# A change to a kernel

A Trainium2 kernel in Tile. Each change is traced through the code before it is run; then its result is given, and at the end why.

## The inputs

From the reference program:

~~~python
D_MODEL = 1024
BATCH = 1
SEQ = 512
DEPTH = 1
CONV_WIDTH_A = D_MODEL // 2
CONV_K = 3
N_HEADS = 8
HEAD_DIM = 64
N_KV_GROUPS = 2
HEADS_PER_GROUP = N_HEADS // N_KV_GROUPS
ATTN_WIDTH = N_HEADS * HEAD_DIM
KV_WIDTH = N_KV_GROUPS * HEAD_DIM
CMP_BLOCK = 32
CMP_STRIDE = 16
SEL_BLOCK = 64
N_SEL = 16
WINDOW = 512
Q_BLOCK = 128
N_NSA_BRANCH = 3
ROPE_THETA = 10000.0
D_FF = 2816
N_MERGE = 2
EPS = 1e-6
NEG = -1e30
FORCE = 1e9
SPLIT_SIZES = [CONV_WIDTH_A, CONV_WIDTH_A, CONV_WIDTH_A, ATTN_WIDTH] + [KV_WIDTH] * 6 + [N_NSA_BRANCH * N_HEADS, N_MERGE * D_MODEL]
IN_COLS = sum(SPLIT_SIZES)
kernel_name = "hybrid_shortconv_nsa_convffn_block"
_drawn_inputs = setup_inputs
def setup_inputs(seed: int = 0) -> dict:
    key = jax.random.key(seed)
    ks = jax.random.split(key, 24)
    L = DEPTH
    nrm = lambda k, shape, scale: jax.random.normal(k, shape, jnp.float32) * scale
    x = jax.random.normal(ks[0], (BATCH, SEQ, D_MODEL), jnp.float32)
    positions = (jnp.arange(SEQ, dtype=jnp.int32)[None, :] + jax.random.randint(ks[1], (BATCH, 1), 0, 1024, dtype=jnp.int32)).astype(jnp.int32)
    return {
        'x': x,
        'positions': positions,
        'norm1_g': 1.0 + nrm(ks[2], (L, D_MODEL), 0.02),
        'w_in': nrm(ks[3], (L, D_MODEL, IN_COLS), D_MODEL ** -0.5),
        'conv_a_w': nrm(ks[4], (L, CONV_K, CONV_WIDTH_A), CONV_K ** -0.5),
        'w_a_out': nrm(ks[5], (L, CONV_WIDTH_A, D_MODEL), CONV_WIDTH_A ** -0.5),
        'q_norm_g': 1.0 + nrm(ks[6], (L, HEAD_DIM), 0.02),
        'k_norm_g': 1.0 + nrm(ks[7], (L, N_NSA_BRANCH, HEAD_DIM), 0.02),
        'cmp_k_pe': nrm(ks[8], (L, CMP_BLOCK, HEAD_DIM), 0.1),
        'cmp_k_w1': nrm(ks[9], (L, CMP_BLOCK * HEAD_DIM, HEAD_DIM), (CMP_BLOCK * HEAD_DIM) ** -0.5),
        'cmp_k_w2': nrm(ks[10], (L, HEAD_DIM, HEAD_DIM), HEAD_DIM ** -0.5),
        'cmp_v_pe': nrm(ks[11], (L, CMP_BLOCK, HEAD_DIM), 0.1),
        'cmp_v_w1': nrm(ks[12], (L, CMP_BLOCK * HEAD_DIM, HEAD_DIM), (CMP_BLOCK * HEAD_DIM) ** -0.5),
        'cmp_v_w2': nrm(ks[13], (L, HEAD_DIM, HEAD_DIM), HEAD_DIM ** -0.5),
        'w_b_out': nrm(ks[14], (L, ATTN_WIDTH, D_MODEL), ATTN_WIDTH ** -0.5),
        'w_o': nrm(ks[15], (L, D_MODEL, D_MODEL), D_MODEL ** -0.5),
        'norm2_g': 1.0 + nrm(ks[16], (L, D_MODEL), 0.02),
        'w_ffn_in': nrm(ks[17], (L, D_MODEL, 2 * D_FF), D_MODEL ** -0.5),
        'ffn_conv_w': nrm(ks[18], (L, CONV_K, D_FF), CONV_K ** -0.5),
        'ffn_conv_b': nrm(ks[19], (L, D_FF), 0.02),
        'w_ffn_out': nrm(ks[20], (L, D_FF, D_MODEL), D_FF ** -0.5),
    }
def setup_inputs(seed=0):
    import zlib
    import numpy as np
    out = dict(_drawn_inputs(seed))
    spreads = {}
    factors = {'norm1_g': 2.953,
     'q_norm_g': 24.8,
     'k_norm_g': 24.663,
     'cmp_k_pe': 8.0,
     'cmp_v_pe': 30.57,
     'norm2_g': 13.837,
     'ffn_conv_b': 20.033}
    for name, (base, spread) in spreads.items():
        noise = np.random.default_rng([zlib.crc32(name.encode()), seed]).standard_normal(out[name].shape)
        drawn = base * np.exp(spread * noise) if base else spread * noise
        out[name] = __import__('jax').numpy.asarray(drawn.astype(out[name].dtype))
    for name, factor in factors.items():
        out[name] = (out[name] * factor).astype(out[name].dtype)
    return out
~~~

## The kernel

This version passes the check below.

~~~python
import math
from contextlib import ExitStack
import numpy as np
import concourse.bass as bass
import concourse.tile as tile
from concourse import mybir
from concourse._compat import with_exitstack
from concourse.masks import make_identity
F32 = mybir.dt.float32
F32R = mybir.dt.float32r
I32 = mybir.dt.int32
AF = mybir.ActivationFunctionType
ALU = mybir.AluOpType
AX = mybir.AxisListType
P = 128
D = 1024
S = 512
KD = D // P
NT = S // P
H = 8
G = 2
HG = H // G
HD = 64
HALF = HD // 2
CW = 512
ATT = H * HD
FF = 2816
NF = FF // P
CMPB = 32
STRIDE = 16
NC = S // STRIDE
EPS = 1e-6
NEG = -1e30
TWO_PI = 2.0 * math.pi
MAGIC = 12582912.0
C_Q = 512
C_V = C_Q + 256
C_G = C_V + 256
TOKC = C_G + 24
NW4 = 8
NWR = 3
NE = 3
NWU = 9
QT_ORDER = (0, 3, 2, 1)
NPT = 2
NF_T = 12
INV_FREQ = (10000.0 ** (-np.arange(HALF) / HALF)).astype(np.float32)
CH = ((0, 350), (350, 700), (700, TOKC))
G1, G2, CAW, FCW, FCB = 0, 8, 16, 28, 94
NPAR = 116
INV, GAIN, PE_, W2 = 0, 32, 288, 320
NPAR2 = 448
def _pieces(x, bits, n):
    out = []
    for _ in range(n - 1):
        e = math.floor(math.log2(abs(x)))
        q = 2.0 ** (e - bits + 1)
        c = math.floor(x / q) * q
        out.append(c)
        x -= c
    return out + [x]
@with_exitstack
def tile_block(ctx: ExitStack, tc: tile.TileContext, xT, pos, par, par2, w_tok, w_a3, w_gate, w_ao, w_bo, w_o,
               w_ff, w_dn, c_w1, out):
    nc = tc.nc
    sb = ctx.enter_context(tc.tile_pool(name="sb", bufs=1, side="left"))
    ps = ctx.enter_context(tc.tile_pool(name="ps", bufs=1, space=bass.MemoryType.PSUM))
    in_ctx = ExitStack()
    pa = in_ctx.enter_context(tc.tile_pool(name="pa", bufs=1, side="left"))
    at_ctx = ExitStack()
    pb = at_ctx.enter_context(tc.tile_pool(name="pb", bufs=1, side="right"))
    pr_ctx = ExitStack()
    pp = pr_ctx.enter_context(tc.tile_pool(name="pp", bufs=1, side="right"))
    def const(shape, name, dt=F32, pool=sb):
        return pool.tile(shape, dt, name=name, tag=name)
    def w_tmp(name, shape):
        t = pp.tile([P, TOKC], F32, name=name, tag="w4", bufs=NW4)
        v = t[:, :math.prod(shape)]
        if len(shape) == 2:
            v = v.rearrange("p (a b) -> p a b", a=shape[0])
        elif len(shape) == 3:
            v = v.rearrange("p (a b c) -> p a b c", a=shape[0], b=shape[1])
        return v
    def bank(tag, name, bufs):
        return ps.tile([P, 512], F32, name=name, tag=tag, bufs=bufs)
    def d_bank(name):
        return bank("d", name, 2)
    def s_bank(name):
        return bank("s", name, 3)
    def t_bank(name):
        return bank("t", name, 2)
    def o_bank(name):
        return bank("o", name, 1)
    def load_w(src, n, name, parts=1, pool=False):
        raw = sb.tile([P, TOKC], F32, name=f"wr_{name}", tag="wr", bufs=NWR)
        hi = sb.tile([P, TOKC], F32R, name=f"wh_{name}", tag="wh", bufs=2)
        lo = sb.tile([P, TOKC], F32R, name=f"wl_{name}", tag="wl", bufs=2)
        step = -(-n // parts)
        for a in range(0, n, step):
            b = min(n, a + step)
            nc.sync.dma_start(raw[:, a:b], src[:, a:b])
            nc.scalar.activation(hi[:, a:b], raw[:, a:b], AF.Copy)
            e = nc.gpsimd if pool else nc.vector
            e.tensor_sub(lo[:, a:b], raw[:, a:b], hi[:, a:b].bitcast(F32))
        return hi, lo
    ones = const([P, P], "ones")
    nc.gpsimd.memset(ones, 1.0)
    warm = const([P, 1], "warm")
    nc.scalar.activation(warm, ones[:, 0:1], AF.Exp)
    wu = d_bank("wu")
    for i in range(NWU):
        nc.tensor.matmul(wu[:, 0:P], ones, ones, start=True, stop=True)
    par_sb = const([P, NPAR], "par")
    nc.scalar.dma_start(par_sb, par)
    xg_h = const([P, KD, S], "xg_h", F32R, pa)
    xg_l = const([P, KD, S], "xg_l", F32R, pa)
    sq_sum = w_tmp("sq_sum", (S,))
    def tok_banks(rnd):
        return ([s_bank(f"pj_s{rnd}{i}") for i in range(3)] + [t_bank(f"pj_t{rnd}{i}") for i in range(2)] +
                [o_bank(f"pj_o{rnd}")])
    def tok_round(rnd, on_k=None):
        banks = tok_banks(rnd)
        for k in range(KD):
            if on_k:
                on_k(k)
            wh, wl = load_w(w_tok[k], TOKC, f"t{rnd}{k}", parts=3 if (rnd == 0 and k == 0) else 1)
            for j in range(2):
                tt = 2 * rnd + j
                ts_ = slice(tt * P, (tt + 1) * P)
                for c, (a, b) in enumerate(CH):
                    acc = banks[3 * j + c][:, :b - a]
                    nc.tensor.matmul(acc, xg_h[:, k, ts_], wh[:, a:b], start=k == 0, stop=False)
                    nc.tensor.matmul(acc, xg_l[:, k, ts_], wh[:, a:b], start=False, stop=False)
                    nc.tensor.matmul(acc, xg_h[:, k, ts_], wl[:, a:b], start=False, stop=k == KD - 1)
        return banks
    def prep_x(k):
        xr = w_tmp(f"xr{k}", (S,))
        nc.sync.dma_start(xr, xT[:, k, :])
        g = par_sb[:, G1 + k:G1 + k + 1]
        for c in ((slice(0, S // 2), slice(S // 2, S)) if k == 0 else (slice(0, S),)):
            nc.scalar.activation(xg_h[:, k, c], xr[:, c], AF.Copy, scale=g)
            nc.vector.scalar_tensor_tensor(xg_l[:, k, c], xr[:, c], g, xg_h[:, k, c].bitcast(F32),
                                           op0=ALU.mult, op1=ALU.subtract)
        if k == 0:
            nc.gpsimd.tensor_mul(sq_sum, xr, xr)
        else:
            sq = w_tmp(f"sq{k}", (S,))
            nc.scalar.activation(sq, xr, AF.Square)
            nc.gpsimd.tensor_add(sq_sum, sq_sum, sq)
    w1s = []
    for kv in range(2):
        w1s.append(w_tmp(f"w1_{kv}", (16, HD)))
    def on_k(k):
        prep_x(k)
        if k == 4:
            rotary_tables()
    pos_i = const([P, NT], "pos_i", I32, pp)
    nc.gpsimd.dma_start(pos_i, pos)
    par2_sb = const([P, NPAR2], "par2", F32, pp)
    nc.gpsimd.dma_start(par2_sb, par2)
    inv_sb = par2_sb[:, INV:INV + HALF]
    g_sb = par2_sb[:, GAIN:GAIN + 4 * HD].rearrange("p (a d) -> p a d", a=4)
    pe_sb = par2_sb[:, PE_:PE_ + 32].rearrange("p (a c) -> p a c", a=2)
    w2_sb = par2_sb[0:HD, W2:W2 + 2 * HD].rearrange("p (a c) -> p a c", a=2)
    tcos = const([P, 3, NT, HD], "tcos", F32, pp)
    tsin = const([P, 3, NT, HD], "tsin", F32, pp)
    def rotary_tables():
        pos_f = const([P, NT], "pos_f", F32, pp)
        nc.vector.tensor_copy(pos_f, pos_i)
        nc.vector.tensor_scalar(g_sb[:, 0], g_sb[:, 0], HD ** -0.5, None, op0=ALU.mult)
        ang = const([P, NT, HALF], "ang", F32, pp)
        n_t = const([P, NT, HALF], "n_t", F32, pp)
        sn = tsin[:, 2, :, HALF:]
        nc.gpsimd.tensor_tensor(ang, pos_f[:, :, None].to_broadcast([P, NT, HALF]),
                                inv_sb[:, None, :].to_broadcast([P, NT, HALF]), op=ALU.mult)
        nc.vector.tensor_scalar(n_t, ang, 1.0 / TWO_PI, MAGIC, op0=ALU.mult, op1=ALU.add)
        nc.vector.tensor_scalar(n_t, n_t, -MAGIC, None, op0=ALU.add)
        for c in _pieces(TWO_PI, 9, 4):
            nc.vector.scalar_tensor_tensor(ang, n_t, -c, ang, op0=ALU.mult, op1=ALU.add)
        nc.vector.tensor_scalar(ang, ang, 3.1415925, -3.1415925, op0=ALU.min, op1=ALU.max)
        hpi = const([P, 1], "hpi", F32, pp)
        nc.gpsimd.memset(hpi, math.pi / 2)
        nc.vector.scalar_tensor_tensor(n_t, ang, -1.0, ang, op0=ALU.mult, op1=ALU.max)
        nc.scalar.activation(sn, ang, AF.Sin)
        nc.scalar.activation(n_t, n_t, AF.Sin, bias=hpi, scale=-1.0)
        cs = n_t
        ns = ang
        nc.vector.tensor_scalar(ns, sn, -1.0, None, op0=ALU.mult)
        for i, gi in enumerate((0, 2, 3)):
            glo = g_sb[:, gi, None, 0:HALF].to_broadcast([P, NT, HALF])
            ghi = g_sb[:, gi, None, HALF:].to_broadcast([P, NT, HALF])
            nc.gpsimd.tensor_tensor(tcos[:, i, :, 0:HALF], cs, glo, op=ALU.mult)
            nc.gpsimd.tensor_tensor(tcos[:, i, :, HALF:], cs, ghi, op=ALU.mult)
            nc.gpsimd.tensor_tensor(tsin[:, i, :, 0:HALF], ns, ghi, op=ALU.mult)
            nc.gpsimd.tensor_tensor(tsin[:, i, :, HALF:], sn, glo, op=ALU.mult)
    banks0 = tok_round(0, on_k)
    for kv in range(2):
        nc.sync.dma_start(w1s[kv], c_w1[:, kv])
    ident = const([P, P], "ident")
    make_identity(nc, ident)
    causal = const([P, P], "causal", F32, pb)
    nc.gpsimd.memset(causal, 0.0)
    nc.gpsimd.affine_select(out=causal, in_=causal, compare_op=ALU.is_ge, fill=NEG, base=0,
                            pattern=[[-1, P]], channel_multiplier=1)
    cm_add = const([P, NT, NC], "cm_add", F32, pb)
    nc.gpsimd.memset(cm_add, 0.0)
    cm_one = const([P, NT, NC], "cm_one", F32, pb)
    nc.gpsimd.memset(cm_one, 1.0)
    for m, f in ((cm_add, NEG), (cm_one, 0.0)):
        nc.gpsimd.affine_select(out=m, in_=m, compare_op=ALU.is_ge, fill=f, base=-(CMPB - 1),
                                pattern=[[P, NT], [-STRIDE, NC]], channel_multiplier=1)
    mhalf = const([P, 12], "mhalf")
    nc.gpsimd.memset(mhalf, -0.5)
    def rsqrt(dst, src, n):
        nc.gpsimd.tensor_tensor(dst, src, mhalf[:, :n], op=ALU.pow)
    def row_scales(total, name, bank_of):
        pr = bank_of(f"pr_{name}")
        for t in range(NT):
            nc.tensor.matmul(pr[:, 2 * t:2 * t + 2], total[:, t * P:(t + 1) * P], ones[:, 0:2], start=True, stop=True)
        ms = sb.tile([P, NT], F32, name=f"ms_{name}", tag="ms")
        nc.vector.tensor_scalar(ms, pr[:, 0:2 * NT].rearrange("p (t two) -> p t two", two=2)[:, :, 0], 1.0 / D, EPS,
                                op0=ALU.mult, op1=ALU.add)
        r = sb.tile([P, NT], F32, name=f"r_{name}", tag=f"r_{name}")
        rsqrt(r, ms, NT)
        for t in range(NT):
            dg = sb.tile([P, P], F32, name=f"dg_{name}{t}", tag="dg", bufs=2)
            nc.vector.tensor_scalar(dg, ident, r[:, t:t + 1], None, op0=ALU.mult)
            nc.tensor.matmul(pr[:, t * P:(t + 1) * P], ones, dg, start=True, stop=True)
        rb = sb.tile([P, S], F32, name=f"rb_{name}", tag="rb")
        nc.scalar.activation(rb, pr, AF.Copy)
        return r, rb
    r1, r1b = row_scales(sq_sum, "n1", d_bank)
    r1sq = const([P, S], "r1sq", F32, pb)
    nc.gpsimd.tensor_mul(r1sq, r1b, r1b)
    def dense(acc, units, first=True, last=True):
        n = len(units)
        for i, (wh, wl, xh, xl) in enumerate(units):
            nc.tensor.matmul(acc, wh, xh, start=first and i == 0, stop=False)
            nc.tensor.matmul(acc, wl, xh, start=False, stop=False)
            nc.tensor.matmul(acc, wh, xl, start=False, stop=last and i == n - 1)
    def w_units(w, xh, xl, nk, k0=0, koff=0):
        wh, wl = w
        return [(wh[:, (koff + k) * P:(koff + k + 1) * P], wl[:, (koff + k) * P:(koff + k + 1) * P],
                 xh[:, k0 + k, :], xl[:, k0 + k, :]) for k in range(nk)]
    kHH = const([P, 4, NC + S], "kHH", F32R, pb)
    kL = const([P, 2, NC + S], "kL", F32R, pb)
    vc_t = const([HD, G, P], "vc_t", F32R, pb)
    kc2s = {}
    def compress_in(kv):
        U = S // 2 + 8
        w = load_w(w_a3[kv], D, f"kc{kv}")
        acc = d_bank(f"pkc{kv}")
        dense(acc, w_units(w, xg_h, xg_l, KD))
        kc2 = w_tmp(f"kc2_{kv}", (3, U))
        nc.gpsimd.memset(kc2, 0.0)
        nc.gpsimd.tensor_copy(kc2[:, 2, 0:16], pe_sb[:, kv])
        for g in range(G):
            for j in range(2):
                nc.vector.tensor_tensor(
                    kc2[j * HD:(j + 1) * HD, g, 0:S // 2],
                    acc[g * HD:(g + 1) * HD, :].rearrange("p (u two) -> p u two", two=2)[:, :, j],
                    r1b[g * HD:(g + 1) * HD, :].rearrange("p (u two) -> p u two", two=2)[:, :, j], op=ALU.mult)
        kc2s[kv] = kc2
    def compress(kv):
        kc2 = kc2s[kv]
        w1_sb = w1s[kv]
        ph = d_bank(f"ph{kv}")
        for kk in range(16):
            nc.tensor.matmul(ph[0:HD, 0:3 * NC], w1_sb[:, kk, :], kc2[:, :, kk:kk + 8 * (NC - 1) + 1:8],
                             start=kk == 0, stop=kk == 15)
        hb = pp.tile([HD, 3, 2 * NC], F32, name=f"hb{kv}", tag="hb")
        z, e, hid = (hb[:, i, :] for i in range(3))
        peb = pp.tile([HD, 1], F32, name=f"peb{kv}", tag="peb")
        nc.vector.tensor_copy(peb, ph[0:HD, 2 * NC:2 * NC + 1])
        nc.vector.tensor_scalar(z, ph[0:HD, 0:2 * NC], peb, None, op0=ALU.add)
        nc.scalar.activation(e, z, AF.Tanh, scale=0.5)
        nc.vector.tensor_scalar(e, e, 0.5, 0.5, op0=ALU.mult, op1=ALU.add)
        nc.vector.tensor_mul(hid, z, e)
        pc = d_bank(f"pc{kv}")
        if kv == 0:
            nc.tensor.matmul(pc[0:2 * NC, 0:HD], hid, w2_sb[:, kv, :], start=True, stop=True)
            kc = pp.tile([2 * NC, HD], F32, name="kcmp", tag="kcmp")
            nc.vector.tensor_copy(kc, pc[0:2 * NC, 0:HD])
            s_ = pp.tile([2 * NC, HD], F32, name="kcmp2", tag="kcmp2")
            ss = pp.tile([2 * NC, 2], F32, name="kss", tag="kss")
            nc.gpsimd.tensor_mul(s_, kc, kc)
            nc.vector.reduce_sum(ss[:, 0:1], s_, axis=AX.X)
            nc.vector.tensor_scalar(ss[:, 0:1], ss[:, 0:1], 1.0 / HD, EPS, op0=ALU.mult, op1=ALU.add)
            nc.gpsimd.tensor_tensor(ss[:, 1:2], ss[:, 0:1], mhalf[0:2 * NC, 0:1], op=ALU.pow)
            nc.vector.scalar_tensor_tensor(kc, kc, ss[:, 1:2], g_sb[0:2 * NC, 1, :], op0=ALU.mult, op1=ALU.mult)
            st = pp.tile([2 * NC, 2 * HD], F32R, name="kst", tag="kst")
            nc.vector.tensor_copy(st[:, 0:HD], kc)
            nc.vector.tensor_sub(st[:, HD:], kc, st[:, 0:HD].bitcast(F32))
            pt = d_bank("pkt")
            nc.tensor.transpose(pt[:, 0:2 * NC], st.bitcast(F32), ident[0:2 * NC, 0:2 * NC])
            for g in range(G):
                gs = slice(g * NC, (g + 1) * NC)
                nc.vector.tensor_copy(kHH[0:HD, g, 0:NC], pt[0:HD, gs])
                nc.vector.tensor_copy(kHH[HD:, g, 0:NC], pt[0:HD, gs])
                nc.vector.tensor_copy(kL[g * HD:(g + 1) * HD, 0, 0:NC], pt[HD:, gs])
        else:
            hd2 = pp.tile([HD, G, 2 * NC], F32, name="hd2", tag="hd2")
            for i in range(2):
                nc.vector.tensor_copy(hd2[:, :, i * NC:(i + 1) * NC], hid.rearrange("p (g n) -> p g n", g=G))
            for g in range(G):
                nc.tensor.matmul(pc[0:2 * NC, g * HD:(g + 1) * HD], hd2[:, g], w2_sb[:, kv, :], start=True, stop=True)
            for g in range(G):
                src = pc[0:2 * NC, g * HD:(g + 1) * HD]
                nc.vector.tensor_copy(vc_t[:, g, 0:HD], src)
                nc.vector.tensor_sub(vc_t[:, g, HD:], src, vc_t[:, g, 0:HD].bitcast(F32))
    v_t = const([P, NT, 4, P], "v_t", F32R, pb)
    gate_n = const([P, NT, 3 * H], "gate_n", F32, pb)
    qT = {}
    def evac(tt, banks):
        a = w_tmp(f"qkv{tt}", (TOKC,))
        for c, (lo, hi) in enumerate(CH):
            nc.scalar.activation(a[:, lo:hi], banks[c][:, :hi - lo], AF.Copy, scale=r1[:, tt:tt + 1])
        return a
    def qkv(tt, a, tp):
        qk = a[:, 0:C_V].rearrange("p (h d) -> p h d", d=HD)
        vv = a[:, C_V:C_G].rearrange("p (h d) -> p h d", d=HD)
        nc.scalar.activation(v_t[:, tt, :, 0:HD], vv, AF.Copy)
        nc.vector.tensor_sub(v_t[:, tt, :, HD:], vv, v_t[:, tt, :, 0:HD].bitcast(F32))
        gt = gate_n[:, tt, :]
        nc.scalar.activation(gt, a[:, C_G:TOKC], AF.Tanh, scale=0.5)
        nc.vector.tensor_scalar(gt, gt, 0.5, 0.5, op0=ALU.mult, op1=ALU.add)
        t2 = w_tmp(f"t2_{tt}", (12, HD))
        nc.scalar.activation(t2, qk, AF.Square)
        st = pp.tile([P, 2, 12], F32, name=f"qst{tt}", tag="qst", bufs=2)
        nc.vector.reduce_sum(st[:, 0], t2, axis=AX.X)
        nc.vector.tensor_scalar(st[:, 0], st[:, 0], 1.0 / HD, EPS, op0=ALU.mult, op1=ALU.add)
        rsqrt(st[:, 1], st[:, 0], 12)
        t1 = w_tmp(f"t1_{tt}", (12, HD))
        t2 = w_tmp(f"t2b_{tt}", (12, HD))
        k4 = lambda t: t[:, 8:12].rearrange("p (b g) d -> p b g d", b=2)
        bq = lambda tab, lo, hi: tab[:, 0, tt, None, lo:hi].to_broadcast([P, 8, hi - lo])
        bk = lambda tab, lo, hi: tab[:, 1:3, tt, None, lo:hi].to_broadcast([P, 2, 2, hi - lo])
        nc.vector.tensor_tensor(t1[:, 0:8], qk[:, 0:8], bq(tcos, 0, HD), op=ALU.mult)
        nc.vector.tensor_tensor(k4(t1), k4(qk), bk(tcos, 0, HD), op=ALU.mult)
        for o, i in ((0, HALF), (HALF, 0)):
            nc.gpsimd.tensor_tensor(t2[:, 0:8, o:o + HALF], qk[:, 0:8, i:i + HALF], bq(tsin, o, o + HALF),
                                    op=ALU.mult)
            nc.gpsimd.tensor_tensor(k4(t2)[:, :, :, o:o + HALF], k4(qk)[:, :, :, i:i + HALF],
                                    bk(tsin, o, o + HALF), op=ALU.mult)
        nc.vector.tensor_add(t1, t1, t2)
        nc.vector.tensor_tensor(t1, t1, st[:, 1, :, None].to_broadcast([P, 12, HD]), op=ALU.mult)
        spq = w_tmp(f"spq{tt}", (8, P))
        spk = w_tmp(f"spk{tt}", (4, P))
        both = lambda t: t.rearrange("p (b g) d -> p b g d", g=G)
        for g in range(G):
            hi, lo = slice(g * HD, (g + 1) * HD), slice((1 - g) * HD, (2 - g) * HD)
            for sp, src in ((spq[:, 4 * g:4 * g + 4], t1[:, 4 * g:4 * g + 4]),
                            (both(spk)[:, :, g], both(t1[:, 8:12])[:, :, g])):
                nc.scalar.activation(sp[:, :, hi].bitcast(F32R), src, AF.Copy)
                nc.vector.tensor_sub(sp[:, :, lo].bitcast(F32R), src, sp[:, :, hi])
        q = pb.tile([P, H, P], F32R, name=f"qT{tt}", tag="qT", bufs=NT)
        qT[tt] = q
        for b in range(3):
            pt = tp(f"pqt{tt}{b}")
            pv = pt.rearrange("p (h t) -> p h t", h=4)
            for i in range(4):
                src = spq[:, 4 * b + i, :] if b < 2 else spk[:, i, :]
                nc.tensor.transpose(pv[:, i, :], src, ident)
            if b < 2:
                nc.scalar.activation(q[:, 4 * b:4 * b + 4, :], pv, AF.Copy)
            else:
                ks = slice(NC + tt * P, NC + (tt + 1) * P)
                k2 = both(pv)
                for g in range(G):
                    hi, lo = slice(g * HD, (g + 1) * HD), slice((1 - g) * HD, (2 - g) * HD)
                    nc.vector.tensor_copy(both(kHH)[0:HD, :, g, ks], k2[hi, :, g])
                    nc.scalar.activation(both(kHH)[HD:, :, g, ks], k2[hi, :, g], AF.Copy)
                    nc.vector.tensor_copy(kL[hi, :, ks], k2[lo, :, g])
    yb_h = const([P, 4, S], "yb_h", F32R, pa)
    yb_l = const([P, 4, S], "yb_l", F32R, pa)
    def attend(pt_, g, qt):
        nk = (qt + 1) * P
        off = NC if qt < NT - 1 else 0
        q = qT[qt]
        hs = slice(g * HD, (g + 1) * HD)
        gates = gate_n[:, qt, g * HG * 3:(g + 1) * HG * 3].rearrange("p (h b) -> p h b", b=3)
        tag = f"{g}{qt}"
        def small(name, n, dt=F32):
            return pt_.tile([P, HG, n], dt, name=f"{name}{tag}", tag=name, bufs=2)
        def scores(w, i, br, a, b):
            h = g * HG + i
            nc.tensor.matmul(w, q[:, h, :], kHH[:, 2 * br + g, a:b], start=True, stop=False)
            nc.tensor.matmul(w, q[hs, h, :], kL[hs, br, a:b], start=False, stop=True)
        def scale_of(sums, br):
            nc.vector.reciprocal(sums, sums)
            nc.vector.tensor_mul(sums, sums, gates[:, :, br:br + 1])
        xc = small("xc", NC)
        if off == 0:
            pcm = t_bank(f"pcm{tag}").rearrange("p (h c) -> p h c", c=P)
            for i in range(HG):
                scores(pcm[:, i, 0:NC], i, 0, 0, NC)
            nc.vector.tensor_tensor(xc, pcm[:, :, 0:NC], cm_add[:, qt, None, :].to_broadcast([P, HG, NC]), op=ALU.add)
        acc = o_bank(f"po{tag}")
        for br in range(2):
            o = off if br == 0 else 0
            e = pt_.tile([P, HG, S], F32, name=f"e{tag}{br}", tag="e", bufs=NE)
            mx = small(f"mx{br}", 1)
            sums = small(f"sums{br}", 1)
            for i in range(HG):
                sc = s_bank(f"sc{tag}{i}{br}")
                scores(sc[:, 0:o + nk], i, br, NC - o, NC + nk)
                if o:
                    nc.vector.tensor_add(xc[:, i, :], sc[:, 0:NC], cm_add[:, qt, :])
                dg = sc[:, o + nk - P:o + nk]
                nc.vector.tensor_add(dg, dg, causal)
                nc.vector.tensor_reduce(mx[:, i], sc[:, o:o + nk], axis=AX.X, op=ALU.max, negate=True)
                nc.scalar.activation(e[:, i, 0:nk], sc[:, o:o + nk], AF.Exp, bias=mx[:, i], accum_out=sums[:, i])
            scale_of(sums, 1 + br)
            for i in range(HG):
                v = e[:, i, 0:nk]
                nc.scalar.activation(v, v, AF.Copy, scale=sums[:, i])
            if br == 0:
                mc = small("mc", 1)
                sc_ = small("sumc", 1)
                nc.vector.tensor_reduce(mc[:, :, 0], xc, axis=AX.X, op=ALU.max)
                nc.vector.tensor_tensor(xc, xc, mc.to_broadcast([P, HG, NC]), op=ALU.subtract)
                nc.scalar.activation(xc, xc, AF.Exp)
                nc.vector.reduce_sum(sc_[:, :, 0], xc, axis=AX.X)
                scale_of(sc_, 0)
                nc.gpsimd.tensor_tensor(xc, xc, cm_one[:, qt, None, :].to_broadcast([P, HG, NC]), op=ALU.mult)
                nc.gpsimd.tensor_tensor(xc, xc, sc_.to_broadcast([P, HG, NC]), op=ALU.mult)
                xs = small("xs", 2 * NC, F32R)
                nc.scalar.activation(xs[:, :, 0:NC], xc, AF.Copy)
                nc.vector.tensor_sub(xs[:, :, NC:], xc, xs[:, :, 0:NC].bitcast(F32))
                pt = t_bank(f"ptc{tag}")
                for i in range(HG):
                    nc.tensor.transpose(pt[0:2 * NC, i * P:(i + 1) * P], xs[:, i, :].bitcast(F32), ident)
                pc = pt_.tile([2 * NC, 512], F32R, name=f"pc{tag}", tag="pc", bufs=1)
                nc.scalar.activation(pc, pt[0:2 * NC, :], AF.Copy)
                nc.tensor.matmul(acc, vc_t[:, g, :], pc, start=True, stop=False)
            for kt in range(qt + 1):
                pt = t_bank(f"pt{tag}{kt}{br}")
                for i in range(HG):
                    nc.tensor.transpose(pt[:, i * P:(i + 1) * P], e[:, i, kt * P:(kt + 1) * P], ident)
                ph = pt_.tile([P, 512], F32R, name=f"ph{tag}{kt}{br}", tag="pth", bufs=NPT)
                pl = pt_.tile([P, 512], F32R, name=f"pl{tag}{kt}{br}", tag="ptl", bufs=NPT)
                nc.scalar.activation(ph, pt, AF.Copy)
                nc.vector.tensor_sub(pl, pt, ph.bitcast(F32))
                w = v_t[:, kt, 2 * br + g, :]
                nc.tensor.matmul(acc, w, ph, start=False, stop=False)
                nc.tensor.matmul(acc, w, pl, start=False, stop=kt == qt and br == 1)
        tmp = pt_.tile([HD, 512], F32, name=f"yt{tag}", tag="yt", bufs=1)
        nc.scalar.activation(tmp, acc[HD:, :], AF.Copy)
        yo = pt_.tile([P, 2, P], F32, name=f"yo{tag}", tag="yo", bufs=1)
        av = acc[0:HD, :].rearrange("p (a b t) -> p a b t", a=2, b=2)
        tv = tmp.rearrange("p (a b t) -> p a b t", a=2, b=2)
        for b in range(2):
            nc.vector.tensor_add(yo[b * HD:(b + 1) * HD], av[:, :, b], tv[:, :, b])
        dst = (slice(None), slice(2 * g, 2 * g + 2), slice(qt * P, (qt + 1) * P))
        nc.scalar.activation(yb_h[dst], yo, AF.Copy)
        nc.gpsimd.tensor_sub(yb_l[dst], yo, yb_h[dst].bitcast(F32))
    ya_h = const([P, 4, S], "ya_h", F32R, pa)
    ya_l = const([P, 4, S], "ya_l", F32R, pa)
    def causal_conv(dst, u, w, bias=None):
        if bias is None:
            nc.vector.tensor_scalar(dst, u[:, 0:S], w[:, 0:1], None, op0=ALU.mult)
        else:
            nc.vector.tensor_scalar(dst, u[:, 0:S], w[:, 0:1], bias, op0=ALU.mult, op1=ALU.add)
        nc.vector.scalar_tensor_tensor(dst, u[:, 1:S + 1], w[:, 1:2], dst, op0=ALU.mult, op1=ALU.add)
        nc.vector.scalar_tensor_tensor(dst, u[:, 2:S + 2], w[:, 2:3], dst, op0=ALU.mult, op1=ALU.add)
    def f_tile(name):
        return pa.tile([P, S + 2], F32, name=name, tag="f", bufs=NF_T)
    def conv_tile(i):
        accs = []
        for j in (1, 2, 0):
            w = load_w(w_a3[2 + 3 * i + j], D, f"a{i}{j}", pool=True)
            acc = d_bank(f"pa{i}{j}")
            dense(acc, w_units(w, xg_h, xg_l, KD))
            if j == 1:
                cs_ = f_tile(f"cs{i}")[:, 0:S]
                nc.vector.tensor_mul(cs_, acc, r1sq)
            elif j == 2:
                u = f_tile(f"u{i}")
                nc.gpsimd.memset(u[:, 0:2], 0.0)
                nc.vector.tensor_mul(u[:, 2:], acc, cs_)
                t = f_tile(f"ct{i}")[:, 0:S]
                causal_conv(t, u, par_sb[:, CAW + 3 * i:CAW + 3 * i + 3])
                nc.gpsimd.tensor_mul(t, t, r1b)
            else:
                nc.vector.tensor_mul(t, acc, t)
                nc.scalar.activation(ya_h[:, i, :], t, AF.Copy)
                nc.vector.tensor_sub(ya_l[:, i, :], t, ya_h[:, i, :].bitcast(F32))
    def gate_tile(j, t):
        w = load_w(w_gate[j], D, f"g{j}", pool=True)
        acc = d_bank(f"pg{j}")
        dense(acc, w_units(w, xg_h, xg_l, KD))
        nc.vector.tensor_mul(t, acc, r1b)
        nc.scalar.activation(t, t, AF.Tanh, scale=0.5)
    mix_a = {}
    def mix_a_pair(i):
        for j in (2 * i, 2 * i + 1):
            mix_a[j] = f_tile(f"ma{j}")[:, 0:S]
            gate_tile(j, mix_a[j])
        w = load_w(w_ao[i], D, f"ao{i}", pool=True)
        for n, j in enumerate((2 * i, 2 * i + 1)):
            acc = d_bank(f"pma{j}")
            dense(acc, w_units(w, ya_h, ya_l, 4, koff=4 * n))
            nc.vector.scalar_tensor_tensor(mix_a[j], mix_a[j], 1.0, acc, op0=ALU.add, op1=ALU.mult)
    a0 = evac(0, banks0[0:3])
    a1 = evac(1, banks0[3:6])
    compress_in(0)
    compress_in(1)
    compress(0)
    compress(1)
    qkv(0, a0, d_bank)
    qkv(1, a1, d_bank)
    banks1 = tok_round(1)
    a2 = evac(2, banks1[0:3])
    a3 = evac(3, banks1[3:6])
    qkv(2, a2, t_bank)
    qkv(3, a3, t_bank)
    pr_ctx.close()
    pt_ = at_ctx.enter_context(tc.tile_pool(name="pt", bufs=1, side="right"))
    for qt in QT_ORDER:
        for g in range(G):
            attend(pt_, g, qt)
    for i in range(4):
        conv_tile(i)
    for i in range(4):
        mix_a_pair(i)
    tb = {}
    for j in range(NF_T - 9):
        tb[j] = f_tile(f"tb{j}")[:, 0:S]
        gate_tile(KD + j, tb[j])
    at_ctx.close()
    px = ctx.enter_context(tc.tile_pool(name="px", bufs=1, side="right"))
    x1 = const([P, KD, S], "x1", F32, px)
    x1g_h = const([P, KD, S], "x1g_h", F32R, px)
    x1g_l = const([P, KD, S], "x1g_l", F32R, px)
    sq2 = const([P, S], "sq2", F32, px)
    mx_ctx = ExitStack()
    pc = mx_ctx.enter_context(tc.tile_pool(name="pc", bufs=1, side="right"))
    mix_h = const([P, KD, S], "mix_h", F32R, pc)
    mix_l = const([P, KD, S], "mix_l", F32R, pc)
    for i in range(4):
        for j in (2 * i, 2 * i + 1):
            if j not in tb:
                tb[j] = pc.tile([P, S], F32, name=f"tb{j}", tag="tb", bufs=2)
                gate_tile(KD + j, tb[j])
        w = load_w(w_bo[i], D, f"bo{i}")
        for n, j in enumerate((2 * i, 2 * i + 1)):
            acc = t_bank(f"pmb{j}")
            dense(acc, w_units(w, yb_h, yb_l, 4, koff=4 * n))
            m = tb[j]
            nc.vector.scalar_tensor_tensor(m, m, 1.0, acc, op0=ALU.add, op1=ALU.mult)
            nc.gpsimd.tensor_add(m, m, mix_a[j])
            nc.scalar.activation(mix_h[:, j, :], m, AF.Copy, scale=0.5)
            nc.vector.scalar_tensor_tensor(mix_l[:, j, :], m, 0.5, mix_h[:, j, :].bitcast(F32),
                                           op0=ALU.mult, op1=ALU.subtract)
    in_ctx.close()
    nc.sync.dma_start(x1, xT)
    for j in range(KD):
        w = load_w(w_o[j], D, f"o{j}")
        acc = d_bank(f"po_{j}")
        dense(acc, w_units(w, mix_h, mix_l, KD))
        g = par_sb[:, G2 + j:G2 + j + 1]
        xj = x1[:, j, :]
        nc.vector.tensor_add(xj, xj, acc)
        nc.scalar.activation(x1g_h[:, j, :], xj, AF.Copy, scale=g)
        nc.vector.scalar_tensor_tensor(x1g_l[:, j, :], xj, g, x1g_h[:, j, :].bitcast(F32),
                                       op0=ALU.mult, op1=ALU.subtract)
        if j == 0:
            nc.gpsimd.tensor_mul(sq2, xj, xj)
        else:
            sq = pc.tile([P, S], F32, name=f"sqb{j}", tag="tb", bufs=2)
            nc.gpsimd.tensor_mul(sq, xj, xj)
            nc.gpsimd.tensor_add(sq2, sq2, sq)
    mx_ctx.close()
    _, r2b = row_scales(sq2, "n2", t_bank)
    pf = ctx.enter_context(tc.tile_pool(name="pf", bufs=1, side="left"))
    a_h = const([P, NF, S], "a_h", F32R, pf)
    a_l = const([P, NF, S], "a_l", F32R, pf)
    c_bufs = []
    for i in range(2):
        u = const([P, S + 2], f"c{i}", F32, pf)
        nc.gpsimd.memset(u[:, 0:2], 0.0)
        c_bufs.append(u)
    for f in range(NF):
        u = c_bufs[f % 2]
        w = load_w(w_ff[f, 0], D, f"fg{f}")
        acc = s_bank(f"pfg{f}")
        dense(acc, w_units(w, x1g_h, x1g_l, KD))
        nc.vector.tensor_mul(u[:, 2:], acc, r2b)
        cv = pf.tile([P, S], F32, name=f"cv{f}", tag="cv", bufs=2)
        causal_conv(cv, u, par_sb[:, FCW + 3 * f:FCW + 3 * f + 3], par_sb[:, FCB + f:FCB + f + 1])
        nc.scalar.activation(cv, cv, AF.Silu)
        w = load_w(w_ff[f, 1], D, f"fu{f}")
        acc = d_bank(f"pfu{f}")
        dense(acc, w_units(w, x1g_h, x1g_l, KD))
        up = pf.tile([P, S], F32, name=f"up{f}", tag="up", bufs=2)
        nc.vector.tensor_mul(up, acc, r2b)
        nc.gpsimd.tensor_mul(up, up, cv)
        nc.scalar.activation(a_h[:, f, :], up, AF.Copy)
        nc.vector.tensor_sub(a_l[:, f, :], up, a_h[:, f, :].bitcast(F32))
    for j in range(KD):
        acc = d_bank(f"pdn{j}")
        for k0 in range(0, NF, KD):
            n = min(KD, NF - k0)
            w = load_w(w_dn[j, :, k0 * P:(k0 + n) * P], n * P, f"dn{j}{k0}")
            dense(acc, w_units(w, a_h, a_l, n, k0=k0), first=k0 == 0, last=k0 + n == NF)
        y = pf.tile([P, S], F32, name=f"y{j}", tag="y", bufs=2)
        nc.vector.tensor_add(y, acc, x1[:, j, :])
        nc.sync.dma_start(out[j], y)
def _tiles(w):
    k, n = w.shape
    return w.reshape(k // P, P, n // P, P).transpose(2, 1, 0, 3).reshape(n // P, P, k)
def _layout(x, positions, norm1_g, w_in, conv_a_w, w_a_out, q_norm_g, k_norm_g, cmp_k_pe, cmp_k_w1, cmp_k_w2,
            cmp_v_pe, cmp_v_w1, cmp_v_w2, w_b_out, w_o, norm2_g, w_ffn_in, ffn_conv_w, ffn_conv_b, w_ffn_out):
    w = w_in[0]
    cols = lambda a, n: w[:, a:a + n]
    q0 = 3 * CW
    kc, vc, ksl, vsl, kwn, vwn = (cols(q0 + ATT + i * P, P) for i in range(6))
    g0 = q0 + ATT + 6 * P
    tok = np.concatenate([cols(q0, ATT), ksl, kwn, vsl, vwn, cols(g0, 3 * H)], axis=1)
    a_b, a_c, a_x = (_tiles(cols(i * CW, CW)) for i in range(3))
    conv = np.stack([a_b, a_c, a_x], axis=1).reshape(-1, P, D)
    chan = lambda v: v.reshape(-1, P).T
    taps = lambda v: v.reshape(3, -1, P).transpose(2, 1, 0).reshape(P, -1)
    par = [chan(norm1_g[0]), chan(norm2_g[0]), taps(conv_a_w[0]), taps(ffn_conv_w[0]), chan(ffn_conv_b[0])]
    pair = lambda v: v.reshape(16, 2 * HD, -1).transpose(1, 0, 2)
    two = lambda t: t.reshape(-1, 2, P, t.shape[2]).transpose(0, 2, 1, 3).reshape(-1, P, 2 * t.shape[2])
    rows = lambda v: np.broadcast_to(v.reshape(1, -1), (P, v.size))
    w2 = np.concatenate([cmp_k_w2[0], cmp_v_w2[0]], axis=1)
    par2 = [rows(INV_FREQ), rows(q_norm_g), rows(k_norm_g[0]), pair(cmp_k_pe[0])[:, :, 0], pair(cmp_v_pe[0])[:, :, 0],
            np.concatenate([w2, np.zeros_like(w2)], axis=0)]
    ff = w_ffn_in[0]
    return dict(
        xT=x[0].T.reshape(KD, P, S).transpose(1, 0, 2),
        pos=positions[0].reshape(NT, P).T,
        par=np.concatenate(par, axis=1),
        par2=np.concatenate(par2, axis=1),
        w_tok=tok.reshape(KD, P, TOKC),
        w_a3=np.concatenate([_tiles(kc), _tiles(vc), conv], axis=0),
        w_gate=_tiles(cols(g0 + 3 * H, 2 * D)),
        w_ao=two(_tiles(w_a_out[0])),
        w_bo=two(_tiles(w_b_out[0])),
        w_o=_tiles(w_o[0]),
        w_ff=np.stack([_tiles(ff[:, :FF]), _tiles(ff[:, FF:])], axis=1),
        w_dn=_tiles(w_ffn_out[0]),
        c_w1=np.stack([pair(cmp_k_w1[0]), pair(cmp_v_w1[0])], axis=1),
    )
def kernel(**inputs):
    import concourse.bacc as bacc
    from concourse.bass_utils import run_bass_kernel_spmd
    nc = bacc.Bacc("TRN2", target_bir_lowering=False, num_devices=1)
    arrays, args = {}, {}
    for name, a in _layout(**{n: np.asarray(v) for n, v in inputs.items()}).items():
        a = np.ascontiguousarray(a)
        arrays[f"in_{name}_dram"] = a
        args[name] = nc.dram_tensor(f"in_{name}_dram", a.shape, mybir.dt.from_np(a.dtype), kind="ExternalInput").ap()
    args["out"] = nc.dram_tensor("out_0_dram", (KD, P, S), F32, kind="ExternalOutput").ap()
    with tile.TileContext(nc, schedule_with_timeline_sim=True) as tc:
        tile_block(tc, **args)
    r = run_bass_kernel_spmd(nc, [arrays], core_ids=[0])
    y = r.results[0]["out_0_dram"]
    return y.reshape(D, S).T.reshape(1, S, D)
~~~

## The check

Each version is built for the chip and then run in the instruction-level simulator with its race detector on. The run must end, and the outputs must be finite and agree with the reference within bounds. A version can fail by a data race, a semaphore race, a deadlock, NaN or inf, wrong values, a read of memory that it has not written, or a refusal by the build. The simulator fills memory that was never written with NaN and refuses most reads of bytes that still belong to an earlier tile. Tile gives a tile its slot at its first write; tiles of one tag take their slots in the order in which the code first writes them, while other ready work may be reordered; a deadlock over slots is found when the kernel is built. The race detector takes semaphore waits and drains, with what follows from them, as order. Queue order serves between TensorE's matmuls and transposes, except in the row-tile case below; on another engine it does not order a compute instruction's write after an earlier compute instruction's read, whatever the distance. It also counts as data races, when nothing orders them, two engines on one PSUM bank and 32-partition quadrant, reads included; two matmuls from different row tiles of one tiling mode into one bank and quadrant; and two Pool instructions in which different Q7 cores both read or both write the same 16 partitions, the cores being counted from each operand's start partition. A wait on an engine's compute instruction covers its earlier compute instructions. Most reads of SBUF or PSUM bytes last written under another tensor's name are refused, padding included.

## Change 1, to the kernel above

~~~diff
--- before.py
+++ after.py
@@ -183,6 +183,7 @@
         nc.vector.scalar_tensor_tensor(n_t, ang, -1.0, ang, op0=ALU.mult, op1=ALU.max)
         nc.scalar.activation(sn, ang, AF.Sin)
         nc.scalar.activation(n_t, n_t, AF.Sin, bias=hpi, scale=-1.0)
+        nc.scalar.activation(warm, ones[:, 0:1], AF.Tanh)
         cs = n_t
         ns = ang
         nc.vector.tensor_scalar(ns, sn, -1.0, None, op0=ALU.mult)
@@ -213,7 +214,7 @@
     nc.gpsimd.memset(mhalf, -0.5)
     def rsqrt(dst, src, n):
         nc.gpsimd.tensor_tensor(dst, src, mhalf[:, :n], op=ALU.pow)
-    def row_scales(total, name, bank_of):
+    def row_scales(total, name, bank_of, dg):
         pr = bank_of(f"pr_{name}")
         for t in range(NT):
             nc.tensor.matmul(pr[:, 2 * t:2 * t + 2], total[:, t * P:(t + 1) * P], ones[:, 0:2], start=True, stop=True)
@@ -222,14 +223,14 @@
                                 op0=ALU.mult, op1=ALU.add)
         r = sb.tile([P, NT], F32, name=f"r_{name}", tag=f"r_{name}")
         rsqrt(r, ms, NT)
+        nc.vector.tensor_tensor(dg, ident[:, None, :].to_broadcast([P, NT, P]), r[:, :, None].to_broadcast([P, NT, P]),
+                                op=ALU.mult)
         for t in range(NT):
-            dg = sb.tile([P, P], F32, name=f"dg_{name}{t}", tag="dg", bufs=2)
-            nc.vector.tensor_scalar(dg, ident, r[:, t:t + 1], None, op0=ALU.mult)
-            nc.tensor.matmul(pr[:, t * P:(t + 1) * P], ones, dg, start=True, stop=True)
+            nc.tensor.matmul(pr[:, t * P:(t + 1) * P], ones, dg[:, t, :], start=True, stop=True)
         rb = sb.tile([P, S], F32, name=f"rb_{name}", tag="rb")
         nc.scalar.activation(rb, pr, AF.Copy)
         return r, rb
-    r1, r1b = row_scales(sq_sum, "n1", d_bank)
+    r1, r1b = row_scales(sq_sum, "n1", d_bank, w_tmp("dg_n1", (NT, P)))
     r1sq = const([P, S], "r1sq", F32, pb)
     nc.gpsimd.tensor_mul(r1sq, r1b, r1b)
     def dense(acc, units, first=True, last=True):
@@ -244,7 +245,7 @@
                  xh[:, k0 + k, :], xl[:, k0 + k, :]) for k in range(nk)]
     kHH = const([P, 4, NC + S], "kHH", F32R, pb)
     kL = const([P, 2, NC + S], "kL", F32R, pb)
-    vc_t = const([HD, G, P], "vc_t", F32R, pb)
+    vc_t = const([P, 2, G, P], "vc_t", F32R, pb)
     kc2s = {}
     def compress_in(kv):
         U = S // 2 + 8
@@ -261,53 +262,57 @@
                     acc[g * HD:(g + 1) * HD, :].rearrange("p (u two) -> p u two", two=2)[:, :, j],
                     r1b[g * HD:(g + 1) * HD, :].rearrange("p (u two) -> p u two", two=2)[:, :, j], op=ALU.mult)
         kc2s[kv] = kc2
-    def compress(kv):
-        kc2 = kc2s[kv]
-        w1_sb = w1s[kv]
-        ph = d_bank(f"ph{kv}")
-        for kk in range(16):
-            nc.tensor.matmul(ph[0:HD, 0:3 * NC], w1_sb[:, kk, :], kc2[:, :, kk:kk + 8 * (NC - 1) + 1:8],
-                             start=kk == 0, stop=kk == 15)
-        hb = pp.tile([HD, 3, 2 * NC], F32, name=f"hb{kv}", tag="hb")
-        z, e, hid = (hb[:, i, :] for i in range(3))
-        peb = pp.tile([HD, 1], F32, name=f"peb{kv}", tag="peb")
-        nc.vector.tensor_copy(peb, ph[0:HD, 2 * NC:2 * NC + 1])
-        nc.vector.tensor_scalar(z, ph[0:HD, 0:2 * NC], peb, None, op0=ALU.add)
+    def compress():
+        ph = d_bank("ph")
+        hb = w_tmp("hb", (10, 2 * NC))[0:HD]
+        z, e, hid = (hb[:, 2 * i:2 * i + 2] for i in range(3))
+        peb = pp.tile([HD, 2], F32, name="peb", tag="peb")
+        for kv in range(2):
+            h = ph[0:HD, kv * P:(kv + 1) * P]
+            for kk in range(16):
+                nc.tensor.matmul(h[:, 0:3 * NC], w1s[kv][:, kk, :], kc2s[kv][:, :, kk:kk + 8 * (NC - 1) + 1:8],
+                                 start=kk == 0, stop=kk == 15)
+            nc.vector.tensor_copy(peb[:, kv:kv + 1], h[:, 2 * NC:2 * NC + 1])
+            nc.vector.tensor_scalar(z[:, kv], h[:, 0:2 * NC], peb[:, kv:kv + 1], None, op0=ALU.add)
         nc.scalar.activation(e, z, AF.Tanh, scale=0.5)
         nc.vector.tensor_scalar(e, e, 0.5, 0.5, op0=ALU.mult, op1=ALU.add)
         nc.vector.tensor_mul(hid, z, e)
-        pc = d_bank(f"pc{kv}")
-        if kv == 0:
-            nc.tensor.matmul(pc[0:2 * NC, 0:HD], hid, w2_sb[:, kv, :], start=True, stop=True)
-            kc = pp.tile([2 * NC, HD], F32, name="kcmp", tag="kcmp")
-            nc.vector.tensor_copy(kc, pc[0:2 * NC, 0:HD])
-            s_ = pp.tile([2 * NC, HD], F32, name="kcmp2", tag="kcmp2")
-            ss = pp.tile([2 * NC, 2], F32, name="kss", tag="kss")
-            nc.gpsimd.tensor_mul(s_, kc, kc)
-            nc.vector.reduce_sum(ss[:, 0:1], s_, axis=AX.X)
-            nc.vector.tensor_scalar(ss[:, 0:1], ss[:, 0:1], 1.0 / HD, EPS, op0=ALU.mult, op1=ALU.add)
-            nc.gpsimd.tensor_tensor(ss[:, 1:2], ss[:, 0:1], mhalf[0:2 * NC, 0:1], op=ALU.pow)
-            nc.vector.scalar_tensor_tensor(kc, kc, ss[:, 1:2], g_sb[0:2 * NC, 1, :], op0=ALU.mult, op1=ALU.mult)
-            st = pp.tile([2 * NC, 2 * HD], F32R, name="kst", tag="kst")
-            nc.vector.tensor_copy(st[:, 0:HD], kc)
-            nc.vector.tensor_sub(st[:, HD:], kc, st[:, 0:HD].bitcast(F32))
-            pt = d_bank("pkt")
-            nc.tensor.transpose(pt[:, 0:2 * NC], st.bitcast(F32), ident[0:2 * NC, 0:2 * NC])
-            for g in range(G):
-                gs = slice(g * NC, (g + 1) * NC)
-                nc.vector.tensor_copy(kHH[0:HD, g, 0:NC], pt[0:HD, gs])
-                nc.vector.tensor_copy(kHH[HD:, g, 0:NC], pt[0:HD, gs])
-                nc.vector.tensor_copy(kL[g * HD:(g + 1) * HD, 0, 0:NC], pt[HD:, gs])
-        else:
-            hd2 = pp.tile([HD, G, 2 * NC], F32, name="hd2", tag="hd2")
-            for i in range(2):
-                nc.vector.tensor_copy(hd2[:, :, i * NC:(i + 1) * NC], hid.rearrange("p (g n) -> p g n", g=G))
-            for g in range(G):
-                nc.tensor.matmul(pc[0:2 * NC, g * HD:(g + 1) * HD], hd2[:, g], w2_sb[:, kv, :], start=True, stop=True)
-            for g in range(G):
-                src = pc[0:2 * NC, g * HD:(g + 1) * HD]
-                nc.vector.tensor_copy(vc_t[:, g, 0:HD], src)
-                nc.vector.tensor_sub(vc_t[:, g, HD:], src, vc_t[:, g, 0:HD].bitcast(F32))
+        for b in range(2):
+            rows = slice((1 - b) * HD, (2 - b) * HD)
+            nc.scalar.activation(vc_t[rows, b], ones[rows, None, :].to_broadcast([HD, G, P]), AF.Copy, scale=0.0)
+        pc = d_bank("pc")
+        nc.tensor.matmul(pc[0:2 * NC, 0:HD], hid[:, 0], w2_sb[:, 0, :], start=True, stop=True)
+        kc = pp.tile([2 * NC, HD], F32, name="kcmp", tag="kcmp")
+        nc.vector.tensor_copy(kc, pc[0:2 * NC, 0:HD])
+        hd4 = hb[:, 6:10].rearrange("p a n -> p (a n)").rearrange("p (g a n) -> p g a n", g=G, a=4)
+        hv = hid[:, 1].rearrange("p (g n) -> p g n", g=G)
+        for i in range(4):
+            nc.gpsimd.tensor_copy(hd4[:, :, i], hv)
+        for g in range(G):
+            src = pc[:, (1 + g) * HD:(2 + g) * HD]
+            nc.tensor.matmul(src, hd4[:, g].rearrange("p a n -> p (a n)"), w2_sb[:, 1, :], start=True, stop=True)
+            for b in range(2):
+                rows = slice(b * HD, (b + 1) * HD)
+                v = vc_t[rows, b, g, :]
+                nc.vector.tensor_copy(v[:, 0:HD], src[rows])
+                nc.vector.tensor_sub(v[:, HD:], src[rows], v[:, 0:HD].bitcast(F32))
+        s_ = pp.tile([2 * NC, HD], F32, name="kcmp2", tag="kcmp2")
+        ss = pp.tile([2 * NC, 2], F32, name="kss", tag="kss")
+        nc.gpsimd.tensor_mul(s_, kc, kc)
+        nc.vector.reduce_sum(ss[:, 0:1], s_, axis=AX.X)
+        nc.vector.tensor_scalar(ss[:, 0:1], ss[:, 0:1], 1.0 / HD, EPS, op0=ALU.mult, op1=ALU.add)
+        nc.gpsimd.tensor_tensor(ss[:, 1:2], ss[:, 0:1], mhalf[0:2 * NC, 0:1], op=ALU.pow)
+        nc.vector.scalar_tensor_tensor(kc, kc, ss[:, 1:2], g_sb[0:2 * NC, 1, :], op0=ALU.mult, op1=ALU.mult)
+        st = pp.tile([2 * NC, 2 * HD], F32R, name="kst", tag="kst")
+        nc.vector.tensor_copy(st[:, 0:HD], kc)
+        nc.vector.tensor_sub(st[:, HD:], kc, st[:, 0:HD].bitcast(F32))
+        pt = pc[:, 3 * HD:4 * HD]
+        nc.tensor.transpose(pt, st.bitcast(F32), ident[0:2 * NC, 0:2 * NC])
+        for g in range(G):
+            gs = slice(g * NC, (g + 1) * NC)
+            nc.vector.tensor_copy(kHH[0:HD, g, 0:NC], pt[0:HD, gs])
+            nc.vector.tensor_copy(kHH[HD:, g, 0:NC], pt[0:HD, gs])
+            nc.vector.tensor_copy(kL[g * HD:(g + 1) * HD, 0, 0:NC], pt[HD:, gs])
     v_t = const([P, NT, 4, P], "v_t", F32R, pb)
     gate_n = const([P, NT, 3 * H], "gate_n", F32, pb)
     qT = {}
@@ -428,11 +433,11 @@
                 nc.scalar.activation(xs[:, :, 0:NC], xc, AF.Copy)
                 nc.vector.tensor_sub(xs[:, :, NC:], xc, xs[:, :, 0:NC].bitcast(F32))
                 pt = t_bank(f"ptc{tag}")
-                for i in range(HG):
-                    nc.tensor.transpose(pt[0:2 * NC, i * P:(i + 1) * P], xs[:, i, :].bitcast(F32), ident)
-                pc = pt_.tile([2 * NC, 512], F32R, name=f"pc{tag}", tag="pc", bufs=1)
-                nc.scalar.activation(pc, pt[0:2 * NC, :], AF.Copy)
-                nc.tensor.matmul(acc, vc_t[:, g, :], pc, start=True, stop=False)
+                for a in range(2):
+                    nc.tensor.transpose(pt[:, a * P:(a + 1) * P],
+                                        xs[:, 2 * a:2 * a + 2, :].rearrange("p h c -> p (h c)").bitcast(F32), ident)
+                pc = pt_.tile([P, 2, P], F32R, name=f"pc{tag}", tag="pc", bufs=1)
+                nc.scalar.activation(pc, pt[:, 0:2 * P].rearrange("p (a t) -> p a t", a=2), AF.Copy)
             for kt in range(qt + 1):
                 pt = t_bank(f"pt{tag}{kt}{br}")
                 for i in range(HG):
@@ -442,8 +447,12 @@
                 nc.scalar.activation(ph, pt, AF.Copy)
                 nc.vector.tensor_sub(pl, pt, ph.bitcast(F32))
                 w = v_t[:, kt, 2 * br + g, :]
-                nc.tensor.matmul(acc, w, ph, start=False, stop=False)
+                nc.tensor.matmul(acc, w, ph, start=kt == 0 and br == 0, stop=False)
                 nc.tensor.matmul(acc, w, pl, start=False, stop=kt == qt and br == 1)
+                if kt == 0 and br == 0:
+                    a4 = acc.rearrange("p (a b t) -> p a b t", a=2, b=2)
+                    for b in range(2):
+                        nc.tensor.matmul(a4[:, :, b], vc_t[:, b, g, :], pc, start=False, stop=False)
         tmp = pt_.tile([HD, 512], F32, name=f"yt{tag}", tag="yt", bufs=1)
         nc.scalar.activation(tmp, acc[HD:, :], AF.Copy)
         yo = pt_.tile([P, 2, P], F32, name=f"yo{tag}", tag="yo", bufs=1)
@@ -505,8 +514,7 @@
     a1 = evac(1, banks0[3:6])
     compress_in(0)
     compress_in(1)
-    compress(0)
-    compress(1)
+    compress()
     qkv(0, a0, d_bank)
     qkv(1, a1, d_bank)
     banks1 = tok_round(1)
@@ -570,8 +578,9 @@
             sq = pc.tile([P, S], F32, name=f"sqb{j}", tag="tb", bufs=2)
             nc.gpsimd.tensor_mul(sq, xj, xj)
             nc.gpsimd.tensor_add(sq2, sq2, sq)
+    dg = pc.tile([P, S], F32, name="dg_n2", tag="tb", bufs=2).rearrange("p (t q) -> p t q", t=NT)
+    _, r2b = row_scales(sq2, "n2", t_bank, dg)
     mx_ctx.close()
-    _, r2b = row_scales(sq2, "n2", t_bank)
     pf = ctx.enter_context(tc.tile_pool(name="pf", bufs=1, side="left"))
     a_h = const([P, NF, S], "a_h", F32R, pf)
     a_l = const([P, NF, S], "a_l", F32R, pf)
~~~

### Trace

1. The diff, hunk by hunk.
- a. An extra `AF.Tanh` write to `warm` on ScalarE.
- b. `row_scales` takes `dg` [P, 4, 128] from the caller and fills it with one `tensor_tensor`; `dg_n1` is a new tile of tag "w4" (`NW4 = 8`).
- c. `vc_t` grows from [64, 2, 128] to [128, 2, 2, 128].
- d. `compress` handles both kv at once: one bank `ph`, `hb` moved to tag "w4", one bank `pc` for three matmuls and the transpose, a zero fill of `vc_t`.
- e. `attend`: two 128-wide transposes, `pc` [128, 2, 128], `start` moved to the first `ph` matmul, two strided matmuls into `a4`.
- f. One call `compress()`.
- g. `dg_n2` in tag "tb" of pool `pc`; `row_scales` moved before `mx_ctx.close()`.

2. Hunks a and b. `warm` is never read, and Tile orders its two writes. `dg[p, t, q] = ident[p, q] * r[p, t]`, the same values as the old per-t tiles. Both inputs are SBUF from partition 0, and all 512 columns are written before the matmuls read them.

3. Can tag "w4" run out of its 8 slots? First writes go in code order, so the count of tiles still needed is taken at each first write.
- Round 0: `sq_sum` stays live; `xr`/`sq` turn over.
- DMAs of `w1_0`, `w1_1`: live `sq_sum`, `w1_0`, `w1_1` = 3.
- `dg_n1`: `sq_sum` is last read by the `pr` matmuls before it; at most 4. It is freed after its four matmuls.
- `a0`, `a1`: live `w1_0`, `w1_1`, `a0`, `a1` = 4.
- `kc2_0`, `kc2_1`: 6. `hb`, first written by `tensor_scalar(z[:, 0], ...)`: 7, while `w1_1` and `kc2_1` still await kv = 1.
- After `compress()`: `a0`, `a1` remain; `qkv` adds `t2`, `t1`, `t2b`, `spq`, `spk`: at most 7.
The peak is 7 of 8, so every new tile finds a slot whose release depends only on earlier code.

4. Tag "d" (2 banks): `pr_n1`, `pkc0`, `pkc1`, `ph`, `pc`, `pqt00`. `ph` is last read by `tensor_scalar(z[:, 1], ...)`; `pc` needs only `pkc1` freed, which `kc2_1` does. No cycle forms.

5. Two groups in `ph`: kv 0 writes columns 0:96, kv 1 columns 128:224, partitions 0:64. The Trainium skill, "PSUM — Partial Sum Buffer", states that a start matmul clears the written-bits of its bank and quadrants but not the data, and that matmuls complete in program order. The kv 0 group ends at kk = 15 before kv 1 starts, so its sums survive. `peb` reads column 64 and 192, both written. VectorE reads against kv 1's matmuls are a same-bank pair in one tile, which Tile serialises.

6. Layout of `hb`: 10 × 64 = 640 ≤ `TOKC` = 792 + ... checked: `C_V` = 768, `C_G` = 1024, `TOKC` = 1048, so it fits. `z` = rows 0:2, `e` = 2:4, `hid` = 4:6, `hd4` = 6:10, which is 256 = 2 × 4 × 32. `hd4[:, :, i]` for i = 0..3 fills all of it. The GpSimd copies read and write SBUF partitions 0:64, so each Q7 core keeps its own 16 partitions.

7. Bank `pc`: columns 0:64 (compressed K, partitions 0:64), 64:128 (g = 0), 128:192 (g = 1), 192:256 (transpose). `hd4[:, g]` is [64, 128], so `src` has 128 partitions holding four copies of the 32 compressed rows. Each matmul stands alone with `start=True`; nothing accumulates. All contract over SBUF partitions 0:64, `st` included, so no second row tile enters the bank. `pt` is [128, 64], the shape of the old `pt[:, 0:2 * NC]`.

8. Who writes `vc_t`? The fill covers b = 0 rows 64:128 and b = 1 rows 0:64 with `1.0 * 0.0`, finite. The copies cover b = 0 rows 0:64 and b = 1 rows 64:128, both g, columns 0:64 hi and 64:128 lo. Every byte has a writer, each with float32r output. In `tensor_sub` for b = 1, the PSUM input and the SBUF input both start at partition 64; only one tensor input comes from PSUM. Is `AF.Copy` with an immediate scale legal? `scale=0.5` on `mix_h` is the same form, and a step-0 middle dimension is a free-dimension step within the partition.

9. The compressed branch. `xs[:, 2a:2a+2, :]` is 128 contiguous columns: head 2a (32 hi, 32 lo), then head 2a+1. After the transpose, `pc[p, a, t]` has head 2a on partitions 0:64 and head 2a+1 on 64:128. `a4[:, a, b]` is columns `a*256 + b*128`, which is head 2a+b at `i * P`. For b = 0 the weights keep rows 0:64: head 0 to columns 0:128, head 2 to 256:384. For b = 1 rows 64:128: head 1 to 128:256, head 3 to 384:512. Each 64-row half holds v twice, matching hi and lo. The sum equals the old one. The activation reads `pt[:, 0:256]`, exactly the written columns.

10. Accumulation in `acc`. For br = 0, kt = 0 the first matmul has `start=True` over 128 partitions × 512 columns and sets every bit; `pl` and both `a4` matmuls add. For qt = 0: br 0 has kt = 0 only with `stop` false, the `a4` pair follows, and br 1, kt = 0 ends the group. For qt = 3, `start` is false for kt = 1..3 and all of br 1. `pc` (bufs 1) is read after `ph`/`pl` of kt = 0, which need tag "t": `ptc` is freed by the activation into `pc`, so no wait is circular.

11. Is the output `a4[:, :, b]` legal? It is [128, 2, 128] with step 256, inside one 2 KiB bank, 256 columns, matching the moving operand's [2, 128]. The PSUM page cited in step 5 says a strided output sets bits on the columns it addresses and that non-contiguous patterns are slow. On extra rules for float32r outputs the Trainium skill does not say; runs here are 128 elements, even and aligned. Some refusal risk stays open.

12. Hunk g. Tag "tb" has 2 slots; `sqb7` is freed by `tensor_add(sq2, sq2, sq)`, and `tb7` earlier. `dg_n2` is [128, 512], the tag's size. `r2b` takes tag "rb" (1 slot) after `r1b`'s last reader, `gate_tile(KD + 7)`, earlier in the code. `sq2` lives in `px`, `rb` in `sb`; neither closes.

13. Space per partition. `vc_t` grows 1024 → 2048 bytes in `pb`. Tag "dg" leaves `sb` (−1024); `pc` in `pt_` shrinks 2048 → 1024; `pp` loses "hb" (768) and "hd2" (512). No phase grows.

14. Weighing. Slots, banks, written bytes and the arithmetic all close. The riskiest new access is the pair of strided matmuls into `a4`, closed for values by `start=kt == 0 and br == 0` on the full-bank matmul issued before them. A build refusal of that output or of the zero fill is the remaining possibility. The forecast is a pass.

Verdict before the run: it passes the check (chance of passing: 77 in 100).

### Result

The version passed the check.

## Why change 1 passed

A near version failed with a data race:

~~~text
PsumBankConflict: PSUM bank conflict (core 0): PE WRITE(po00_1024) and the earlier PE WRITE(po00_1024) both use PSUM bank 7, partitions 0-31, and nothing orders them: the earlier instruction is PE instruction #586 and engine PE is only synchronized with PE instructions through #577. PSUM collision: two Tensor Engine matmuls from different row tiles (stationary operands at SBUF partitions 0 and 64, tiling mode 64x128) write the same PSUM bank quadrant (partitions 0-127 and 0-127) without ordering. The PE array runs different row tiles of one tiling mode concurrently; on trn2 this is NRT error 1004 (PSUM_COLLISION) at 4 or more fp32 columns per matmul and silently wrong sums at 1-2 columns.
[cut]
~~~

From that version to this one (the hunks that bear on the fault; one other is left out):

~~~diff
--- before.py
+++ after.py
@@ -246,5 +246,5 @@
     kHH = const([P, 4, NC + S], "kHH", F32R, pb)
     kL = const([P, 2, NC + S], "kL", F32R, pb)
-    vc_t = const([P, G, P], "vc_t", F32R, pb)
+    vc_t = const([P, 2, G, P], "vc_t", F32R, pb)
     kc2s = {}
     def compress_in(kv):
@@ -278,9 +278,12 @@
         nc.vector.tensor_scalar(e, e, 0.5, 0.5, op0=ALU.mult, op1=ALU.add)
         nc.vector.tensor_mul(hid, z, e)
+        for b in range(2):
+            rows = slice((1 - b) * HD, (2 - b) * HD)
+            nc.scalar.activation(vc_t[rows, b], ones[rows, None, :].to_broadcast([HD, G, P]), AF.Copy, scale=0.0)
         pc = d_bank("pc")
         nc.tensor.matmul(pc[0:2 * NC, 0:HD], hid[:, 0], w2_sb[:, 0, :], start=True, stop=True)
         kc = pp.tile([2 * NC, HD], F32, name="kcmp", tag="kcmp")
         nc.vector.tensor_copy(kc, pc[0:2 * NC, 0:HD])
-        hd4 = pp.tile([HD, G, 4, NC], F32, name="hd4", tag="hd4")
+        hd4 = hb[:, 6:10].rearrange("p a n -> p (a n)").rearrange("p (g a n) -> p g a n", g=G, a=4)
         hv = hid[:, 1].rearrange("p (g n) -> p g n", g=G)
         for i in range(4):
@@ -289,6 +292,9 @@
             src = pc[:, (1 + g) * HD:(2 + g) * HD]
             nc.tensor.matmul(src, hd4[:, g].rearrange("p a n -> p (a n)"), w2_sb[:, 1, :], start=True, stop=True)
-            nc.vector.tensor_copy(vc_t[:, g, 0:HD], src)
-            nc.vector.tensor_sub(vc_t[:, g, HD:], src, vc_t[:, g, 0:HD].bitcast(F32))
+            for b in range(2):
+                rows = slice(b * HD, (b + 1) * HD)
+                v = vc_t[rows, b, g, :]
+                nc.vector.tensor_copy(v[:, 0:HD], src[rows])
+                nc.vector.tensor_sub(v[:, HD:], src[rows], v[:, 0:HD].bitcast(F32))
         s_ = pp.tile([2 * NC, HD], F32, name="kcmp2", tag="kcmp2")
         ss = pp.tile([2 * NC, 2], F32, name="kss", tag="kss")
@@ -433,8 +439,4 @@
                 pc = pt_.tile([P, 2, P], F32R, name=f"pc{tag}", tag="pc", bufs=1)
                 nc.scalar.activation(pc, pt[:, 0:2 * P].rearrange("p (a t) -> p a t", a=2), AF.Copy)
-                a4 = acc.rearrange("p (a b t) -> p a b t", a=2, b=2)
-                for b in range(2):
-                    rows = slice(b * HD, (b + 1) * HD)
-                    nc.tensor.matmul(a4[:, :, b], vc_t[rows, g, :], pc[rows], start=True, stop=False)
             for kt in range(qt + 1):
                 pt = t_bank(f"pt{tag}{kt}{br}")
@@ -446,6 +448,10 @@
                 nc.vector.tensor_sub(pl, pt, ph.bitcast(F32))
                 w = v_t[:, kt, 2 * br + g, :]
-                nc.tensor.matmul(acc, w, ph, start=False, stop=False)
+                nc.tensor.matmul(acc, w, ph, start=kt == 0 and br == 0, stop=False)
                 nc.tensor.matmul(acc, w, pl, start=False, stop=kt == qt and br == 1)
+                if kt == 0 and br == 0:
+                    a4 = acc.rearrange("p (a b t) -> p a b t", a=2, b=2)
+                    for b in range(2):
+                        nc.tensor.matmul(a4[:, :, b], vc_t[:, b, g, :], pc, start=False, stop=False)
         tmp = pt_.tile([HD, 512], F32, name=f"yt{tag}", tag="yt", bufs=1)
         nc.scalar.activation(tmp, acc[HD:, :], AF.Copy)
~~~

The riskiest place is the pair of matmuls that add the compressed branch into `acc`. The near version issued `nc.tensor.matmul(a4[:, :, b], vc_t[rows, g, :], pc[rows], start=True, stop=False)` with `rows` 0:64, then 64:128. That fits the message: stationary operands at SBUF partitions 0 and 64, tiling mode 64x128, both writing `po00`. The rule comes from the message and agrees with the Trainium skill, "PSUM — Partial Sum Buffer": different row tiles must not write one bank at once. Queue order does not separate them.

This version contracts over all 128 partitions: `vc_t[:, b, g, :]` against the whole `pc`. The zero fill `AF.Copy, scale=0.0` blanks the unwanted 64 rows, so each b still picks one head of each pair, with a single row tile.

The near version had a second fault (not run, the race came first): `start=True` at b = 1 clears the bits that b = 0 set, so the following `ph` matmul would overwrite heads 0 and 2. Here `start=kt == 0 and br == 0` sits on one full-bank matmul and both `a4` matmuls add.

`scores` alternates `kL[hs, ...]` at partitions 0 and 64 too, but `hs` is fixed within one `attend` call, so one bank tile sees one 64-row tile. The simulator pass settles nothing about the chip.

The trace in hindsight. The forecast was right. Steps 8 to 10 decided it: zero halves, head mapping, one `start`. The trace did not name the row-tile rule for `acc`; step 7 applied it to bank `pc` alone, and step 14 closed the `a4` pair for values.

Step 6 is false in "`TOKC` = 792 + ..."; `TOKC` = 1024 + 24 = 1048, as the step then states. Step 3 bounds `qkv` at "at most 7" by counting five tiles at once beside `a0`, `a1`; the bound holds. Its 7 at `hb` is an overcount too: `w1_0` and `kc2_0` are last read by the kv 0 matmuls before that write, so five tiles are needed there and the peak is 6, at `kc2_1`.

The doubts that steps 11 and 14 left open are settled: the build accepts the strided output `a4[:, :, b]` and the zero fill.

To carry over. When several matmuls write one PSUM bank and quadrant, check the start partition and row count of each stationary operand: in one tiling mode, slices at partitions 0 and 64 are different row tiles that queue order does not separate. Where they accumulate into one group, check also that one `start=True` alone opens that group.
